# A change to a kernel

A Trainium2 kernel in raw Bass. Each change is traced through the code before it is run; then its result is given, and at the end why.

## The inputs

From the reference program:

~~~python
D_MODEL = 1024
BATCH = 1
SEQ = 512
DEPTH = 1
D_MIX = D_MODEL
HEAD_SIZE = 64
RWKV_DIM = D_MIX // 2
RWKV_HEADS = RWKV_DIM // HEAD_SIZE
POOL_DIM = D_MIX - RWKV_DIM
POOL_WINDOWS = (2, 4, 8, 16)
POOL_GROUPS = len(POOL_WINDOWS)
POOL_GROUP_DIM = POOL_DIM // POOL_GROUPS
DECAY_LORA = max(32, int(round(1.8 * D_MODEL ** 0.5 / 32)) * 32)
AAA_LORA = max(32, int(round(1.8 * D_MODEL ** 0.5 / 32)) * 32)
GATE_LORA = max(32, int(round(0.6 * D_MODEL ** 0.8 / 32)) * 32)
N_DIR = 2
RWKV_IN = 3 * RWKV_DIM + N_DIR * DECAY_LORA + N_DIR * AAA_LORA + GATE_LORA
D_IN = RWKV_IN + POOL_DIM
RWKV_SPLITS = (RWKV_DIM, 2 * RWKV_DIM, 3 * RWKV_DIM,
               3 * RWKV_DIM + N_DIR * DECAY_LORA,
               3 * RWKV_DIM + N_DIR * DECAY_LORA + N_DIR * AAA_LORA)
GN_EPS = 64e-5
RMS_EPS = 1e-5
N_KEYS = 128
N_EXPERTS = N_KEYS * N_KEYS
PEER_HEADS = 8
PEER_TOPK = 16
PEER_QDIM = 256
PEER_KHALF = PEER_QDIM // 2
PEER_BLOCK = 128
DEPTH_2 = 2
CHUNK = 64
def setup_inputs(seed=0):
    out = dict(first_inputs(seed))
    for name, value in second_inputs(seed + 1).items():
        if name != "x":
            out[name + "_2"] = value
    return out
def setup_inputs(seed=0):
    import zlib
    import numpy as np
    out = dict(_drawn_inputs(seed))
    spreads = {}
    factors = {'mem_norm_2': 8.0,
     'gla_gate_b_2': 3.506,
     'gla_out_norm_2': 13.565,
     'mem_qk_norm_2': 8.0,
     'conv_b_2': 2.848}
    for name, (base, spread) in spreads.items():
        noise = np.random.default_rng([zlib.crc32(name.encode()), seed]).standard_normal(out[name].shape)
        drawn = base * np.exp(spread * noise) if base else spread * noise
        out[name] = __import__('jax').numpy.asarray(drawn.astype(out[name].dtype))
    for name, factor in factors.items():
        out[name] = (out[name] * factor).astype(out[name].dtype)
    return out
~~~

## The kernel

This version passes the check below. Parts that the changes do not touch are left out, as marked.

~~~python
from contextlib import ExitStack
import concourse.bass as bass
from concourse import mybir
F32 = mybir.dt.float32
BF16 = mybir.dt.bfloat16
U32 = mybir.dt.uint32
I32 = mybir.dt.int32
ALU = mybir.AluOpType
ACT = mybir.ActivationFunctionType
AX = mybir.AxisListType.X
P = 128
ALIGN = 256
S = 512
ST = S // P
# ... lines 15 to 18 left out
RT = RW // P
LORA = 64
GATE = 160
POOL_WINDOWS = (2, 4, 8, 16)
# ... lines 23 to 32 left out
MEM = 256
MT = MEM // P
MEM_HEADS = 4
DH = 6
GH = 4
GK = 96
# ... lines 39 to 58 left out
class Chip:
    def __init__(self):
        self.taken, self.apart = [], []
    def semaphore(self, nc, name):
        self.taken.append(nc.alloc_semaphore(name=name))
        return self.taken[-1]
def out_ahead(nc, c, name, w, k_tiles):
    taken, c.taken = c.taken, []
    stream = out_stream(nc, c, name, w, k_tiles, 2, places(c.h, 4 * S, 2) + [None, None])
    c.apart, c.taken = c.taken, taken
    return stream
def clear_semaphores(nc, c):
    nc.clear_and_free_semaphores(c.taken)
    nc.all_engine_barrier()
    c.taken, c.apart = c.apart, []
# ... lines 74 to 112 left out
def refine_root(nc, dve, done, count, of, inv, t):
    for ins in (lambda: nc.vector.tensor_tensor(t, of, inv, ALU.mult),
                lambda: nc.vector.tensor_tensor(t, t, inv, ALU.mult),
                lambda: nc.vector.tensor_scalar(t, t, -0.5, 1.5, ALU.mult, ALU.add),
                lambda: nc.vector.tensor_tensor(inv, inv, t, ALU.mult)):
# ... lines 118 to 133 left out
class SplitWeights:
    RAW = 4
    def __init__(self, nc, c, ctx, name, w, per_piece, pieces, turn, width=P, raw=None, side=None, split=2, order=None):
# ... lines 137 to 141 left out
        self.raw = ring("raw", self.RAW) if raw is None else raw
# ... lines 143 to 178 left out
    def products(self, pe, i, b, out, x_high, x_low, rows=lambda k: P, ready=None):
        pe.wait_ge(self.low_made, i * self.turn + b + 1 + self.RAW)
        piece, s = b % self.pieces, b % self.SPLIT
        for k in range(self.per_piece):
            at = piece * self.per_piece + k
            r = slice(0, rows(at))
            if ready is not None:
# ... lines 186 to 196 left out
class LateNorm:
    def __init__(self, nc, c, name, sq, total, log, inv=None, eps=EPS, refined=False, before=None):
        ctx = self.room = ExitStack() if before is None else before.room
# ... lines 200 to 203 left out
        self.nc, self.c, self.gain, self.eps, self.refined = nc, c, name, eps, refined
        self.sq, self.total, self.log = sq, total, log
        if before is None:
# ... lines 207 to 213 left out
        self.inv = sb("inv", [P, S])[:, :] if inv is None else inv
        self.bias_set, self.high_made, self.low_made = sem("bias_set"), sem("high_made"), sem("low_made")
        self.squared, self.added, self.summed, self.rooted = sem("squared"), sem("added"), sem("summed"), sem("rooted")
# ... lines 217 to 220 left out
    def part_high(self, dve, k):
        self.nc.vector.tensor_scalar(self.high[:, k, :].bitcast(F32R), self.c.x[:, k, :], col(self.c, self.gain, k), None,
                                     ALU.mult).then_inc(self.high_made, 1)
    def part_low(self, dve, k):
        dve.wait_ge(self.high_made, k + 1)
        self.nc.vector.scalar_tensor_tensor(out=self.low[:, k, :].bitcast(F32R), in0=self.c.x[:, k, :], scalar=col(self.c, self.gain, k),
                                            in1=self.high[:, k, :], op0=ALU.mult, op1=ALU.subtract).then_inc(self.low_made, 1)
    def part_high_act(self, act, k):
        self.nc.scalar.activation(self.high[:, k, :].bitcast(F32R), self.c.x[:, k, :], ACT.Copy, scale=col(self.c, self.gain, k)).then_inc(self.high_made, 1)
    def square(self, act, k):
        if k >= 2:
            act.wait_ge(self.added, max(k - 2, 1))
        self.nc.scalar.activation(self.sq[:, k % 2, :], self.c.x[:, k, :], ACT.Square).then_inc(self.squared, 1)
    def add_square(self, dve, k):
        if k == 0:
            return
        dve.wait_ge(self.squared, k + 1)
        if k >= 2:
            dve.wait_ge(self.added, k - 1)
        before = self.total if k >= 2 else self.sq[:, 0, :]
        self.nc.vector.tensor_tensor(self.total, before, self.sq[:, k % 2, :], ALU.add).then_inc(self.added, 1)
    def sum(self, pe):
        pe.wait_ge(self.added, DT - 1)
        self.nc.tensor.matmul(self.ps[:, :], self.c.ones[:, :], self.total, start=True, stop=True).then_inc(self.summed, 1)
    def root(self, act):
        act.wait_ge(self.bias_set, 1)
        act.wait_ge(self.summed, 1)
        self.nc.scalar.activation(self.log, self.ps[:, :], ACT.Ln, scale=1.0 / D, bias=self.bias[:, 0:1]).then_inc(self.rooted, 1)
        act.wait_ge(self.rooted, 1)
        self.nc.scalar.activation(self.inv, self.log, ACT.Exp, scale=-0.5).then_inc(self.rooted, 1)
    def refine(self, dve):
        dve.wait_ge(self.rooted, 2)
        if self.refined:
            self.nc.vector.tensor_scalar(self.mean[:, :], self.ps[:, :], 1.0 / D, self.eps, ALU.mult, ALU.add).then_inc(self.refined_, 1)
            dve.wait_ge(self.refined_, 1)
            refine_root(self.nc, dve, self.refined_, 1, self.mean[:, :], self.inv, self.log)
# ... lines 257 to 305 left out
def residual_split(nc, c, name, stream, k_tiles, parts, high, low, begun=0, whole=None, rows=lambda k: P, late=None, following=None, ahead=0, store=None, shared=False):
# ... lines 307 to 310 left out
    with ExitStack() as ctx:
# ... lines 312 to 318 left out
        splits = following if following is not None and isinstance(following, SplitWeights) else None
        with nc.Block() as block:
            @block.sync
            def _(sp):
                for b in range(begun, pieces):
                    stream.load(sp, b)
                    if splits and b == pieces - 7:
                        if whole is not None:
# ... lines 327 to 334 left out
                elif following is not None:
                    for b in range(ahead):
                        following.load(sp, b)
                if store is not None:
# ... lines 339 to 350 left out
            if late or whole is not None:
                @block.scalar
                def _(act):
                    if whole is not None:
# ... lines 355 to 363 left out
            def _(dve):
                if late:
                    late.begin(dve)
                if whole is not None:
# ... lines 368 to 394 left out
            def _(pe):
# ... lines 396 to 401 left out
                for part, (k0, k1) in enumerate(spans):
                    for k in range(k0, k1):
                        if whole is not None:
# ... lines 405 to 455 left out
def feed_forward(nc, c, name, weights, down, late, conv, ff_high, ff_low, after=None, following=None, ahead=0, store=None):
# ... lines 457 to 461 left out
    with ExitStack() as ctx:
# ... lines 463 to 477 left out
        with nc.Block() as block:
            @block.sync
            def _(sp):
# ... lines 481 to 485 left out
                if following is not None:
# ... lines 487 to 490 left out
                if store is not None:
# ... lines 492 to 519 left out
            def _(act):
# ... lines 521 to 533 left out
                if after is not None:
# ... lines 535 to 539 left out
            def _(dve):
# ... lines 541 to 546 left out
                def turn_steps(i, first, last):
                    for s in range(slots):
# ... lines 549 to 554 left out
                        nc.vector.tensor_tensor(ps[s][:, :], ps[s][:, :], late.inv, ALU.mult).then_inc(scaled, 1)
# ... lines 556 to 574 left out
                if after is not None:
                    after.begin(dve)
                for j, (tile, part) in enumerate(down.order):
# ... lines 578 to 583 left out
                    if after is not None and tile < DT - 1:
# ... lines 585 to 615 left out
def mixer_in(nc, c, x_t, w, p_t, o, room, keep, pool_w, inv_count, tanh_w, ups):
# ... lines 617 to 622 left out
    with late.room, ExitStack() as ctx:
# ... lines 624 to 634 left out
        kept = c.semaphore(nc, "in_kept")
# ... lines 636 to 647 left out
        with nc.Block() as block:
            @block.sync
            def _(sp):
# ... lines 651 to 664 left out
                sp.wait_ge(late.summed, 1)
# ... lines 666 to 732 left out
            def _(dve):
# ... lines 734 to 776 left out
                for j, tile in enumerate(order):
                    i, s = j // slots, j % slots
                    weights.wait_tile(dve, i, s)
                    nc.vector.tensor_tensor(ps[s][:, :], ps[s][:, :], late.inv, ALU.mult).then_inc(scaled, 1)
# ... lines 781 to 918 left out
def mixer_gates(nc, c, p_t, tanh_w, ups, kk, lw, a, kd, gate, bonus, ahead):
    with ExitStack() as ctx:
# ... lines 921 to 925 left out
        length, inv = sb("length", [P, RT, S]), sb("inv", [P, RT, S])
        less_k_a = sb("less_k_a", [P, RT])
        sq, ksum = c.h[:, 0:RT, :], c.h[:, RT:2 * RT, :]
# ... lines 929 to 931 left out
        squared, length_summed, bounded, rooted = sem("squared"), sem("length_summed"), sem("bounded"), sem("rooted")
# ... lines 933 to 938 left out
        with nc.Block() as block:
            @block.scalar
            def _(act):
                def square(m):
                    nc.scalar.activation(sq[:, m, :], p_t[:, T_K + m, :], ACT.Square, scale=col(c, "k_k", m)).then_inc(squared, 1)
                def root(n):
                    act.wait_ge(bounded, 2 * n + 2)
                    nc.scalar.activation(half(inv, n), half(length, n), ACT.Ln).then_inc(rooted, 1)
                    act.wait_ge(rooted, 3 * n + 1)
                    nc.scalar.activation(half(inv, n), half(inv, n), ACT.Exp, scale=-0.5).then_inc(rooted, 1)
                    act.wait_ge(rooted, 3 * n + 2)
                    nc.scalar.activation(half(sq, n), half(inv, n), ACT.Square).then_inc(rooted, 1)
# ... lines 951 to 979 left out
            def _(pe):
                def length_of(m):
                    pe.wait_ge(squared, m + 1)
                    nc.tensor.matmul(pb[:, m, :], c.ones64[:, :], sq[:, m, :], start=True, stop=True).then_inc(length_summed, 1)
# ... lines 984 to 1012 left out
            def _(dve):
# ... lines 1014 to 1025 left out
                def refine(n):
                    t = half(sq, n)
                    dve.wait_ge(rooted, 3 * n + 3)
                    nc.vector.scalar_tensor_tensor(out=t, in0=half(length, n), scalar=-0.5, in1=t, op0=ALU.mult, op1=ALU.mult).then_inc(stepped, 1)
                    for m in (2 * n, 2 * n + 1):
                        nc.vector.scalar_tensor_tensor(out=kk[:, m, :], in0=p_t[:, T_K + m, :], scalar=col(c, "k_k", m), in1=inv[:, m, :],
# ... lines 1032 to 1056 left out
def norm_and_out(nc, c, name, forward, backward, gate, bonus, y_high, y_low, w_out, late, following):
# ... lines 1058 to 1062 left out
    with ExitStack() as ctx:
# ... lines 1064 to 1070 left out
        sq, log, inv, step = (sb(x, [P, 2, S]) for x in ("sq", "log", "inv", "step"))
# ... lines 1072 to 1074 left out
        eps_set, centre_made, centred, squared, spread, rooted = (
            sem(x) for x in ("eps_set", "centre_made", "centred", "squared", "spread", "rooted"))
# ... lines 1077 to 1080 left out
        with nc.Block() as block:
# ... lines 1082 to 1100 left out
            def _(pe):
# ... lines 1102 to 1106 left out
                def variance(m):
                    pe.wait_ge(squared, m + 1)
                    if m >= 2:
                        pe.wait_ge(refined, 3 * (m - 2) + 1)
                    nc.tensor.matmul(var[:, m % 2, :], c.ones64[:, :], sq[:, m % 2, :], start=True, stop=True).then_inc(spread, 1)
# ... lines 1112 to 1150 left out
            def _(act):
                def square(m):
# ... lines 1153 to 1155 left out
                    nc.scalar.activation(sq[:, m % 2, :], dev[:, m % 2, :], ACT.Square).then_inc(squared, 1)
                def root(m):
# ... lines 1158 to 1162 left out
                    nc.scalar.activation(inv[:, m % 2, :], log[:, m % 2, :], ACT.Exp, scale=-0.5).then_inc(rooted, 1)
                    act.wait_ge(rooted, 3 * m + 2)
                    nc.scalar.activation(sq[:, m % 2, :], inv[:, m % 2, :], ACT.Square).then_inc(rooted, 1)
# ... lines 1166 to 1190 left out
            def _(dve):
                def gate_dev(m):
                    dve.wait_ge(squared, m + 1)
                    nc.vector.scalar_tensor_tensor(out=gate[:, m, :], in0=dev[:, m % 2, :], scalar=col(c, "ln_w", m),
                                                   in1=gate[:, m, :], op0=ALU.mult, op1=ALU.mult).then_inc(dev_gated, 1)
                def refine(m):
                    r, t = inv[:, m % 2, :], step[:, m % 2, :]
                    dve.wait_ge(rooted, 3 * m + 3)
                    nc.vector.scalar_tensor_tensor(out=t, in0=var[:, m % 2, :], scalar=HEAD * GN_EPS, in1=sq[:, m % 2, :],
# ... lines 1200 to 1282 left out
        nothing = lambda at: None
# ... lines 1284 to 1575 left out
def peer_scores(nc, c, weights, late, keys_t, scores, topk, ahead):
# ... lines 1577 to 1579 left out
    with ExitStack() as ctx:
# ... lines 1581 to 1587 left out
        kept = c.semaphore(nc, "wq_kept")
# ... lines 1589 to 1592 left out
        with nc.Block() as block:
# ... lines 1594 to 1615 left out
            def _(dve):
# ... lines 1617 to 1624 left out
                for j in range(tiles):
# ... lines 1626 to 1630 left out
                    nc.vector.tensor_tensor(q[:, j % slots, :], ps[j % slots][:, :], late.inv, ALU.mult).then_inc(q_ready, 1)
                    k = j - first_unit
                    if 0 <= k < DT:
                        nc.vector.scalar_tensor_tensor(out=c.h[:, k, :], in0=c.x[:, k, :], scalar=col(c, "norm2", k), in1=late.inv,
# ... lines 1635 to 1763 left out
        both = best[:, :, :].rearrange("p (h a) k -> p h a k", a=2)
# ... lines 1765 to 1808 left out
def first_choice_and_memory(nc, c, a, topk, h_n, table, ahead):
    with ExitStack() as ctx:
# ... lines 1811 to 1814 left out
        sq = sb("sq", [P, DT, MEM])
        log = sb("log", [P, MEM])
        inv = sb("inv", [P, MEM])
# ... lines 1818 to 1822 left out
        key_sq, key_log, key_inv = ([sb(f"key_{x}{n}", [P, 2, MEM]) for n in range(2)] for x in ("sq", "log", "inv"))
# ... lines 1824 to 1833 left out
        squared, summed, logged, rooted = sem("squared"), sem("summed"), sem("logged"), sem("rooted")
        root_turned, root_kept = sem("root_turned"), sem("root_kept")
        key_done, key_copied, key_rooted, key_squared, key_summed, key_logged, key_raised, key_normed, key_kept = (
            sem(f"key_{x}") for x in ("done", "copied", "rooted", "squared", "summed", "logged", "raised", "normed", "kept"))
        value_done, value_kept = sem("value_done"), sem("value_kept")
        with nc.Block() as block:
# ... lines 1840 to 1856 left out
            def _(pool):
                topk.count_ranks(nc.gpsimd)
                nc.gpsimd.memset(eps[:, :], EPS).then_inc(eps_set, 1)
                for n in range(2):
                    pool.wait_ge(rooted, 1)
                    pool.wait_ge(key_copied, n + 1)
                    nc.gpsimd.tensor_tensor(c.mem_k[n][:, :, :], c.mem_k[n][:, :, :], inv[:, :].unsqueeze(1).to_broadcast([P, 2, MEM]),
# ... lines 1864 to 1878 left out
            def _(act):
# ... lines 1880 to 1882 left out
                def square_key(n):
                    act.wait_ge(key_rooted, n + 1)
                    nc.scalar.activation(key_sq[n][:, :, :], c.mem_k[n][:, :, :], ACT.Square).then_inc(key_squared, 1)
# ... lines 1886 to 1903 left out
                for n in range(4):
                    nc.scalar.activation(sq[:, 2 * n:2 * n + 2, :], ahead.homes[n][:, :, :], ACT.Square).then_inc(squared, 1)
                for k in range(DT):
                    ahead.scale(c, 1, k).then_inc(scaled_made, 1)
                act.wait_ge(summed, 1)
# ... lines 1909 to 1911 left out
                nc.scalar.activation(inv[:, :], log[:, :], ACT.Exp, scale=-0.5).then_inc(rooted, 1)
# ... lines 1913 to 1927 left out
            def _(pe):
# ... lines 1929 to 1952 left out
                pe.wait_ge(squared, 4)
                for k in range(DT):
                    mm = nc.tensor.matmul(ps_sum[:, 0:MEM], c.ones[:, :], sq[:, k, :], start=(k == 0), stop=(k == DT - 1))
                mm.then_inc(summed, 1)
                key(1)
                pe.wait_ge(rooted, 1)
                for t in range(MT):
                    mm = nc.tensor.transpose(ps_inv[:, t, :], inv[:, t * P:(t + 1) * P], c.ident[:, :])
# ... lines 1961 to 2438 left out
                with dve.Fori(0, KEYS // per - 1) as i:
                    turn(i, False)
                turn(KEYS // per - 1, True)
                dve.wait_ge(row_summed, KEYS + 4)
                nc.vector.tensor_tensor(row_sum[:, 0, :], row_sum[:, 0, :], row_sum[:, 1, :], ALU.add).then_inc(rows_added, 1)
                dve.wait_ge(used, KEYS + SLOTS)
                for k in range(DT):
                    dve.wait_ge(row_turned, k + 1)
                    nc.vector.tensor_tensor(c.x[:, k, :], acc[k][:, :], c.x[:, k, :], ALU.add).then_inc(added, 1)
            @block.tensor
            def _(pe):
                def products(i, b, start=False, stop=False):
                    pe.wait_ge(low_made, i * BODY + b + 1 + 4)
                    pe.wait_ge(w_low_made, i * BODY + b + 1 + 2)
                    s = b % SLOTS
                    for k in range(DT):
                        mm = three_passes(nc, acc[k][:, P:S], high[:, s, k, :], low[:, s, k, :], w_high[:, s, :], w_low[:, s, :], start=start, stop=stop)
                    mm.then_inc(used, 1)
                for b in range(BODY):
                    products(0, b, start=(b == 0))
                with pe.Fori(1, KEYS // BODY - 1) as i:
                    for b in range(BODY):
                        products(i, b)
                for b in range(BODY):
                    products(KEYS // BODY - 1, b, stop=(b == BODY - 1))
                pe.wait_ge(rows_added, 1)
                for k in range(DT):
                    nc.tensor.transpose(acc[k][:, 0:P], row_sum[:, 0, k * P:(k + 1) * P], c.ident[:, :]).then_inc(row_turned, 1)
def diff_attention(nc, c, qk, v, strips, lam, mem_k, mem_v, projection):
    heads = [("diff", h) for h in range(DH)] + [("mem", t) for t in range(MEM_HEADS // 2)]
    items = [(kind, h, at) for kind, h in heads for at in range(ST)]
    n_items = len(items)
    logs = 4
    with ExitStack() as ctx:
        def sb(name, shape):
            return ctx.enter_context(nc.sbuf_tensor(f"da_{name}", shape, F32))
        def sem(name):
            return c.semaphore(nc, f"da_{name}")
        logits = sb("logits", [P, logs, 2, S])
        least = sb("least", [P, 2, 2])
        sums = sb("sums", [P, 2, 2])
        per = sb("per", [P, 2, 2])
        weights_t = sb("weights_t", [P, 2, ST, P])
        out = sb("out", [P, S])
        sq = sb("sq", [P, S])
        inv = sb("inv", [P, S])
        gain = sb("gain", [P, 1])
        none = sb("none", [P, MEM])
        vz = sb("vz", [P, MT, MEM_HEADS, P])
        ps = [[ctx.enter_context(nc.psum_tensor(f"da_ps{a}{b}", [P, S], F32)) for b in range(2)] for a in range(2)]
        pt = [ctx.enter_context(nc.psum_tensor(f"da_pt{a}", [P, ST, P], F32)) for a in range(2)]
        po = [ctx.enter_context(nc.psum_tensor(f"da_po{a}", [P, S], F32)) for a in range(2)]
        made, zeroed, placed = sem("constants_made"), sem("zeroed"), sem("memory_values_placed")
        scored, biased, raised, inverted, second_made, weighed = (sem(n) for n in ("scored", "biased", "raised", "inverted", "second_made", "weighed"))
        turned, kept, summed = sem("turned"), sem("kept"), sem("summed")
        taken, squared, normed, logged, rooted, finished = (sem(n) for n in ("taken", "squared", "normed", "logged", "rooted", "finished"))
        def width(i):
            kind, _, at = items[i]
            return (at + 1) * P if kind == "diff" else MEM
        def blocks(i):
            if items[i][0] == "diff":
                return [(kt, 0, kt * P) for kt in range(items[i][2] + 1)]
            return [(2 * j + kt, j, kt * P) for j in range(2) for kt in range(MT)]
        def head_behind(s, lag):
            i = s - lag
            return i // ST if 0 <= i < n_items and i % ST == ST - 1 else None
        def diff_behind(s, lag):
            n = head_behind(s, lag)
            return n if n is not None and n < DH else None
        steps = n_items + 8
        with nc.Block() as block:
            @block.sync
            def _(sp):
                for b in range(2):
                    projection.load(sp, b)
            @block.gpsimd
            def _(pool):
                nc.gpsimd.memset(none[:, :], 0.0).then_inc(zeroed, 1)
                nc.gpsimd.memset(vz[:, :, :, :], 0.0).then_inc(zeroed, 1)
                pool.wait_ge(zeroed, 2)
# ... lines 2519 to 2524 stand in the diff
                    kind, h, at = items[i]
                    here = slice(at * P, (at + 1) * P)
                    if i >= 2:
                        pe.wait_ge(biased, 2 * (i - 1))
                    for j in range(2):
                        rows = slice(j * HEAD, (j + 1) * HEAD)
                        if kind == "diff":
                            queries, keys = qk[rows, h, here], qk[rows, DH + h, 0:width(i)]
                        else:
                            queries, keys = qk[rows, 2 * DH + h, here], mem_k[rows, h, :]
                        nc.tensor.matmul(ps[i % 2][j][:, 0:width(i)], queries, keys, start=True, stop=True).then_inc(scored, 1)
                def turn(i):
                    pe.wait_ge(weighed, i + 1)
                    if i >= 2:
                        pe.wait_ge(kept, i - 1)
                    for place, j, k in blocks(i):
                        mm = nc.tensor.transpose(pt[i % 2][:, place, :], logits[:, i % logs, j, k:k + P], c.ident[:, :])
                    mm.then_inc(turned, 1)
                def add_values(i):
                    kind, h, at = items[i]
                    pe.wait_ge(kept, i + 1)
                    if at == 0 and i // ST >= 2:
                        pe.wait_ge(logged, i // ST - 1)
                    if i == DH * ST:
                        pe.wait_ge(placed, MEM_HEADS)
                    mine = blocks(i)
                    for n, (place, j, k) in enumerate(mine):
                        values = v[:, k // P, h * P:(h + 1) * P] if kind == "diff" else vz[:, k // P, 2 * h + j, :]
                        mm = nc.tensor.matmul(po[i // ST % 2][:, at * P:(at + 1) * P], values, weights_t[:, i % 2, place, :],
                                              start=(n == 0), stop=(n == len(mine) - 1))
# ... lines 2555 to 2560 stand in the diff
                        score(s)
                    if 0 <= s - 3 < n_items:
                        turn(s - 3)
                    if 0 <= s - 4 < n_items:
                        add_values(s - 4)
                    if diff_behind(s, 6) is not None:
                        length(diff_behind(s, 6))
            @block.vector
            def _(dve):
                def bias(i, j):
                    kind, h, at = items[i]
                    n = width(i)
                    dve.wait_ge(scored, 2 * i + j + 1)
                    if i >= logs:
                        dve.wait_ge(turned, i - logs + 1)
                    by = strips[:, h, S - n:S] if kind == "diff" else none[:, :]
                    nc.vector.tensor_tensor_reduce(out=logits[:, i % logs, j, 0:n], in0=ps[i % 2][j][:, 0:n], in1=by, scale=1.0, scalar=-NEG,
                                                   op0=ALU.add, op1=ALU.min, accum_out=least[:, i % 2, j:j + 1]).then_inc(biased, 1)
                def invert(i):
                    dve.wait_ge(raised, 2 * i + 2)
                    nc.vector.reciprocal(per[:, i % 2, :], sums[:, i % 2, :]).then_inc(inverted, 1)
                def second(i):
                    dve.wait_ge(inverted, i + 1)
                    if items[i][0] == "mem":
                        return
                    mine = logits[:, i % logs, 1, 0:width(i)]
                    nc.vector.tensor_scalar(mine, mine, per[:, i % 2, 1:2], lam[:, 0:1], ALU.mult, ALU.mult).then_inc(second_made, 1)
                def weigh(i):
                    n, both = width(i), logits[:, i % logs, :, 0:width(i)]
                    if items[i][0] == "mem":
                        nc.vector.tensor_tensor(both, both, per[:, i % 2, :].unsqueeze(2).to_broadcast([P, 2, n]), ALU.mult).then_inc(weighed, 1)
                        return
                    dve.wait_ge(second_made, i + 1)
                    nc.vector.scalar_tensor_tensor(out=both[:, 0, :], in0=both[:, 0, :], scalar=per[:, i % 2, 0:1], in1=both[:, 1, :],
# ... lines 2595 to 2605 stand in the diff
                for s in range(steps):
                    if s == DH * ST:
                        dve.wait_ge(zeroed, 2)
                    if s < n_items:
                        bias(s, 0)
                    if 0 <= s - 1 < n_items:
                        invert(s - 1)
                    if s < n_items:
                        bias(s, 1)
                    if 0 <= s - 1 < n_items:
                        second(s - 1)
                    if diff_behind(s, 5) is not None:
# ... lines 2618 to 2625 stand in the diff
                    mine = logits[:, i % logs, j, 0:width(i)]
                    act.wait_ge(biased, 2 * i + j + 1)
                    nc.scalar.activation(mine, mine, ACT.Exp, scale=-1.0, bias=least[:, i % 2, j:j + 1], accum_out=sums[:, i % 2, j:j + 1]).then_inc(raised, 1)
                def keep(i):
                    act.wait_ge(turned, i + 1)
                    if i >= 2:
                        act.wait_ge(summed, i - 1)
# ... lines 2633 to 2640 stand in the diff
                    act.wait_ge(logged, h + 1)
                    nc.scalar.activation(inv[:, :], sq[:, :], ACT.Exp, scale=-0.5).then_inc(rooted, 1)
                def take_memory(t):
                    act.wait_ge(summed, (DH + t + 1) * ST)
                    nc.scalar.activation(c.y[:, DH + t, :], po[(DH + t) % 2][:, :], ACT.Copy).then_inc(taken, 1)
                nc.scalar.preload_act_table_set("natural_log_exp_and_others")
                act.wait_ge(made, 2)
                for s in range(steps):
                    if s < n_items:
                        raise_(s, 0)
                        raise_(s, 1)
                    if 0 <= s - 3 < n_items:
                        keep(s - 3)
                    h = head_behind(s, 5)
                    if h is not None:
                        square(h) if h < DH else take_memory(h - DH)
                    if diff_behind(s, 6) is not None:
                        root(diff_behind(s, 6))
def memory_attention(nc, c, name, q, k, v, tile_at, r, projection):
    with ExitStack() as ctx:
        def sb(name_, shape):
            return ctx.enter_context(nc.sbuf_tensor(f"{name}_{name_}", shape, F32))
        def sem(name_):
            return c.semaphore(nc, f"{name}_{name_}")
        vz = sb("vz", [P, MT, MEM_HEADS, P])
        w = sb("w", [P, 2, 2, MEM])
        low = sb("low", [P, 2, 2])
        sums = sb("sums", [P, 2, 2])
        w_t = sb("w_t", [P, 2, 4, P])
        ps = [ctx.enter_context(nc.psum_tensor(f"{name}_ps{a}", [P, 2, S], F32)) for a in range(2)]
        pt = [ctx.enter_context(nc.psum_tensor(f"{name}_pt{a}", [P, 4, P], F32)) for a in range(2)]
        po = [ctx.enter_context(nc.psum_tensor(f"{name}_po{a}", [P, S], F32)) for a in range(2)]
        spread = sem("v_spread")
        placed = sem("v_placed")
        scored = sem("scored")
        maxed = sem("maxed")
        raised = sem("raised")
        inverted = sem("inverted")
        weighed = sem("weighed")
        turned = sem("turned")
        kept = sem("kept")
        summed = sem("summed")
        steps = [(t, s) for t in range(2) for s in range(ST)]
        n_steps = len(steps)
        with nc.Block() as block:
            @block.sync
            def _(sp):
                for b in range(2):
                    projection.load(sp, b)
            @block.gpsimd
            def _(pool):
                nc.gpsimd.memset(vz[:, :, :, :], 0.0).then_inc(spread, 1)
                pool.wait_ge(spread, 1)
                for h in range(MEM_HEADS):
                    at = h % 2 * HEAD
                    nc.gpsimd.tensor_copy(vz[:, :, h, at:at + HEAD], v[:, :, h * HEAD:(h + 1) * HEAD]).then_inc(placed, 1)
                for n in range(2 * GH):
                    nc.gpsimd.tensor_tensor(c.y[0:GK, n, :], c.y[0:GK, n, :], r[0:GK, n, :], ALU.mult)
            @block.tensor
            def _(pe):
                for i in range(n_steps + 2):
                    if i < n_steps:
                        t, s = steps[i]
                        if i >= 2:
                            pe.wait_ge(raised, 2 * (i - 1))
                        for h in range(2):
                            rows = slice(h * HEAD, (h + 1) * HEAD)
                            mm = nc.tensor.matmul(ps[i % 2][:, h, 0:MEM], q[rows, t, s * P:(s + 1) * P], k[rows, t, :], start=True, stop=True)
                        mm.then_inc(scored, 1)
                    if i >= 2:
                        j = i - 2
                        t, s = steps[j]
                        pe.wait_ge(kept, j + 1)
                        pe.wait_ge(placed, MEM_HEADS)
                        for n in range(4):
                            h, kt = n // 2, n % 2
                            mm = nc.tensor.matmul(po[t][:, s * P:(s + 1) * P], vz[:, kt, 2 * t + h, :], w_t[:, j % 2, n, :],
                                                  start=(n == 0), stop=(n == 3))
                        mm.then_inc(summed, 1)
                    if 1 <= i <= n_steps:
# ... lines 2721 to 2743 left out
            def _(act):
                nc.scalar.preload_act_table_set("natural_log_exp_and_others")
                for i in range(n_steps + 1):
# ... lines 2747 to 2753 left out
                    if i:
                        j = i - 1
                        act.wait_ge(turned, j + 1)
                        if j >= 2:
                            act.wait_ge(summed, j - 1)
                        nc.scalar.activation(w_t[:, j % 2, :, :], pt[j % 2][:, :, :], ACT.Copy).then_inc(kept, 1)
                for t in range(2):
                    act.wait_ge(summed, (t + 1) * ST)
                    nc.scalar.activation(c.y[:, tile_at + t, :], po[t][:, :], ACT.Copy)
# ... lines 2763 to 2771 left out
def project_diff(nc, c, a, stream, begun, qk, v, strips, lam):
# ... lines 2773 to 2776 left out
    with ExitStack() as ctx:
# ... lines 2778 to 2783 left out
        turned = sb("bias_turned", [P, DH, S])
        head_inv = sb("head_inv", [P, 2, S])
        hot = sb("bias_hot", [BUCKETS, far])
        line = sb("bias_line", [DH, far])
        flip = sb("bias_flip", [P, P])
        tab = sb("bias_table", [BUCKETS, DH])
        small = sb("small", [P, 32])
        gain, head_gain, pair = small[:, 0:DT], small[:, 8:11], small[:, 11:13]
# ... lines 2792 to 2795 left out
        scratch = nc.dram_tensor("bias_scratch", [DH, far], F32).ap()
# ... lines 2797 to 2801 left out
        squared, summed, totalled, rooted, stepped, root_made = (sem(n) for n in ("squared", "summed", "totalled", "rooted", "stepped", "root_made"))
# ... lines 2803 to 2810 left out
        with nc.Block() as block:
            @block.sync
            def _(sp):
# ... lines 2814 to 2821 left out
                source = bass.AP(tensor=scratch.tensor, offset=0, ap=[[1, P], [far, DH], [1, S]])
# ... lines 2823 to 2836 left out
            def _(act):
# ... lines 2838 to 2853 left out
                for k in range(DT):
                    nc.scalar.activation(high[:, k, :].bitcast(F32R), c.x[:, k, :], ACT.Copy, scale=gain[:, k:k + 1]).then_inc(x_high, 1)
                for k in range(DT):
                    if k >= 2:
                        act.wait_ge(summed, 2 * max(k - 2, 1))
                    nc.scalar.activation(sq_x[:, k % 2, :], c.x[:, k, :], ACT.Square).then_inc(squared, 1)
                    nc.scalar.activation(sq_w[:, k % 2, :], c.x[:, k, :], ACT.Square, scale=col(c, "norm_f", k)).then_inc(squared, 1)
# ... lines 2861 to 2872 left out
                for j in range(tiles):
# ... lines 2874 to 2876 left out
                    nc.scalar.activation(head_sq[:, j % 2, :], qk[:, j, :], ACT.Square).then_inc(head_squared, 1)
# ... lines 2878 to 2883 left out
            def _(dve):
                def x_part(k):
                    dve.wait_ge(x_high, k + 1)
                    nc.vector.scalar_tensor_tensor(out=low[:, k, :].bitcast(F32R), in0=c.x[:, k, :], scalar=gain[:, k:k + 1], in1=high[:, k, :],
                                                   op0=ALU.mult, op1=ALU.subtract).then_inc(x_low, 1)
                def add_squares(k):
                    dve.wait_ge(squared, 2 * k + 2)
                    if k >= 2:
                        dve.wait_ge(summed, 2 * (k - 1))
                    for sq, total in ((sq_x, sum_x), (sq_w, sum_w)):
                        nc.vector.tensor_tensor(total, total if k >= 2 else sq[:, 0, :], sq[:, k % 2, :], ALU.add).then_inc(summed, 1)
# ... lines 2895 to 2897 left out
                def head_scale(j):
                    dve.wait_ge(head_rooted, j + 1)
                    g = head_gain[:, 0:1] if j < DH else head_gain[:, 1:2] if j < 2 * DH else head_gain[:, 2:3]
# ... lines 2901 to 2906 left out
                nc.vector.tensor_tensor(gain, col(c, "norm_f", 0, DT), col(c, "attn0", 0, DT), ALU.mult).then_inc(constant, 1)
# ... lines 2908 to 2921 left out
                for k in range(1, DT):
# ... lines 2923 to 2926 left out
                    if k in (5, 6):
                        dve.wait_ge(looked_up, k - 4)
                        if k == 5:
                            nc.vector.tensor_copy(line[:, 0:S], lengths[0][0:DH, :]).then_inc(line_made, 1)
                        else:
                            nc.vector.tensor_copy(line[:, S:far], lengths[1][0:DH, 0:P]).then_inc(line_made, 1)
# ... lines 2933 to 2941 left out
                for u in range(units):
                    if first_flip < u <= first_flip + DH:
# ... lines 2944 to 2960 left out
                dve.wait_ge(strip_kept, DH)
# ... lines 2962 to 2964 left out
            def _(pe):
# ... lines 2966 to 3011 left out
                nc.tensor.matmul(lengths[0][0:DH, :], tab[:, :], hot[:, 0:S], start=True, stop=True).then_inc(looked_up, 1)
                nc.tensor.matmul(lengths[1][0:DH, 0:P], tab[:, :], hot[:, S:far], start=True, stop=True).then_inc(looked_up, 1)
                for u in range(2, units):
                    tile(u) if u < tiles else values(u - tiles)
                    if u == 3:
                        pe.wait_ge(line_made, 2)
                        pe.wait_ge(summed, 2 * (DT - 1))
# ... lines 3019 to 3030 left out
                    if first_flip <= u < first_flip + DH:
# ... lines 3032 to 3039 left out
def gla_attention(nc, c, qk, v, r, log_a, output_gates, late):
    chunks = S // GC
    steps = chunks - 1
    with ExitStack() as ctx:
# ... lines 3044 to 3062 left out
        sq = sb("sq", [GK, 2, S])
        inv = sb("inv", [GK, S])
# ... lines 3065 to 3067 left out
        po = [ctx.enter_context(nc.psum_tensor(f"gla_po{n}", [P, S], F32)) for n in range(2)]
# ... lines 3069 to 3074 left out
        gate_bank = po + [spare] * (2 * GH - 2)
        out_bank = lambda h, a: po[a] if h + 1 < GH else (spare, po[0])[a]
# ... lines 3077 to 3082 left out
        summed, gaps = sem("decays_summed"), sem("decays_left")
# ... lines 3084 to 3088 left out
        squared, normed, logged, rooted = sem("squared"), sem("normed"), sem("logged"), sem("rooted")
        y_made = sem("y_made")
        pool_met, dve_met = sem("pool_wait_met"), sem("vector_wait_met")
        with nc.Block() as block:
# ... lines 3093 to 3113 left out
            def _(dve):
# ... lines 3115 to 3121 left out
                def decays(h):
                    if h:
                        dve.wait_ge(decay_made, h)
                    nc.vector.tensor_tensor_scan(g[:, :], restart[:, :], log_a[0:GK, h, :], 0.0, ALU.mult, ALU.add).then_inc(summed, 1)
                    dve.wait_ge(summed, h + 1)
# ... lines 3127 to 3167 left out
                def finish(h):
                    dve.wait_ge(rooted, h + 1)
                    for a in range(2):
                        nc.vector.scalar_tensor_tensor(out=c.y[0:GK, h * 2 + a, :], in0=out_bank(h, a)[0:GK, :], scalar=col(c, "gla_out", a, parts=GK),
                                                       in1=inv[:, :], op0=ALU.mult, op1=ALU.mult).then_inc(y_made, 1)
                def keep_gates(n):
                    dve.wait_ge(output_gates.used, n + 1)
                    nc.vector.tensor_tensor(r[0:GK, n, :], gate_bank[n][0:GK, :], late.inv[0:GK, :], ALU.mult).then_inc(gates_kept, 1)
# ... lines 3176 to 3192 left out
                for s in range(GH + 1):
# ... lines 3194 to 3211 left out
                    if s:
                        finish(s - 1)
            @block.scalar
            def _(act):
                def raise_(h):
                    act.wait_ge(summed, h + 1)
# ... lines 3218 to 3230 left out
                def root(h):
                    for a in range(2):
# ... lines 3233 to 3235 left out
                        nc.scalar.activation(sq[:, a, :], out_bank(h, a)[0:GK, :], ACT.Square).then_inc(squared, 1)
# ... lines 3237 to 3241 left out
                    nc.scalar.activation(inv[:, :], pn, ACT.Ln, scale=1.0 / GV, bias=c.eps[0:GK, 0:1]).then_inc(logged, 1)
                    act.wait_ge(logged, h + 1)
                    nc.scalar.activation(inv[:, :], inv[:, :], ACT.Exp, scale=-0.5).then_inc(rooted, 1)
# ... lines 3245 to 3264 left out
            def _(pe):
# ... lines 3266 to 3318 left out
                def lengths(h):
                    pe.wait_ge(squared, 2 * h + 2)
# ... lines 3321 to 3324 left out
                    for a in range(2):
                        mm = nc.tensor.matmul(pn, c.ones[0:GK, 0:GK], sq[:, a, :], start=(a == 0), stop=(a == 1))
# ... lines 3327 to 3477 left out
def project_gla(nc, c, a, stream, begun, late, output_gates, qk, v, r, mem_q, log_a):
# ... lines 3479 to 3490 left out
    with ExitStack() as ctx:
# ... lines 3492 to 3512 left out
        with nc.Block() as block:
# ... lines 3514 to 3527 left out
            def _(act):
# ... lines 3529 to 3554 left out
                for j in range(2):
                    act.wait_ge(kept, first_mq + j + 1)
                    nc.scalar.activation(head_sq[:, j, :], mem_q[:, j, :], ACT.Square).then_inc(head_squared, 1)
# ... lines 3558 to 3565 left out
            def _(dve):
                def keep(u):
# ... lines 3568 to 3570 left out
                    bank, inv = ps[u % ring][0:m, :], late.inv[0:m, :]
                    if kind == "gq":
                        nc.vector.scalar_tensor_tensor(out=qk[0:m, n, :], in0=bank, scalar=float(GK) ** -0.5, in1=inv, op0=ALU.mult, op1=ALU.mult).then_inc(kept, 1)
                    else:
                        out = {"gl": low_rank[:, :], "mq": mem_q[:, n % 2, :], "gk": qk[0:m, GH + n % GH, :]}[kind]
                        nc.vector.tensor_tensor(out, bank, inv, ALU.mult).then_inc(kept, 1)
# ... lines 3577 to 3607 left out
            def _(pe):
# ... lines 3609 to 3638 left out
                for u in range(units):
# ... lines 3640 to 3642 left out
                    if u == 2:
                        pe.wait_ge(late.rooted, 2)
                        for t in range(ST):
                            mm = nc.tensor.transpose(late.ps[:, t * P:(t + 1) * P], late.inv[:, t * P:(t + 1) * P], c.ident[:, :])
# ... lines 3647 to 3660 left out
def attention_layer(nc, c, a, layer, stream, late=None):
    with ExitStack() as ctx:
# ... lines 3663 to 3665 left out
        if layer == 0:
            qk = sb("qk", [P, 14, S])
            strips = sb("strips", [P, DH, S])
# ... lines 3669 to 3761 left out
def shape_constants(np):
    t = np.arange(S)
    inv = [1.0 / (np.clip(t + w // 2, 0, S) - np.clip(t - w // 2, 0, S)) for w in POOL_WINDOWS]
# ... lines 3765 to 3770 left out
    return {"inv_count": np.stack(inv).astype(np.float32),
# ... lines 3772 to 3784 left out
~~~

## The check

Each version is built for the chip and then run in the instruction-level simulator with its race detector on. The run must end, and the outputs must be finite and agree with the reference within bounds. A version can fail by a data race, a semaphore race, a deadlock, NaN or inf, wrong values, a read of memory that it has not written, or a refusal by the build. The simulator fills memory that was never written with NaN and refuses most reads of bytes that still belong to an earlier tile.

## Change 1, to the kernel above

~~~diff
--- before.py
+++ after.py
@@ -2519,6 +2519,9 @@
                 for h in range(MEM_HEADS):
                     at = h % 2 * HEAD
                     nc.gpsimd.tensor_copy(vz[:, :, h, at:at + HEAD], mem_v[:, :, h * HEAD:(h + 1) * HEAD]).then_inc(placed, 1)
+                for h in range(DH):
+                    pool.wait_ge(rooted, h + 1)
+                    nc.gpsimd.tensor_tensor(c.y[:, h, :], out[:, :], inv[:, :], ALU.mult).then_inc(finished, 1)
             @block.tensor
             def _(pe):
                 def score(i):
@@ -2555,6 +2558,7 @@
                     mm.then_inc(summed, 1)
                 def length(h):
                     pe.wait_ge(squared, h + 1)
+                    pe.wait_ge(taken, h + 1)
                     nc.tensor.matmul(po[h % 2][:, :], c.ones[:, :], sq[:, :], start=True, stop=True).then_inc(normed, 1)
                 for s in range(steps):
                     if s < n_items:
@@ -2595,11 +2599,9 @@
                                                    op0=ALU.mult, op1=ALU.add).then_inc(weighed, 1)
                 def take_out(h):
                     dve.wait_ge(summed, (h + 1) * ST)
-                    nc.vector.tensor_copy(out[:, :], po[h % 2][:, :]).then_inc(taken, 1)
-                def finish(h):
-                    dve.wait_ge(rooted, h + 1)
-                    nc.vector.scalar_tensor_tensor(out=c.y[:, h, :], in0=out[:, :], scalar=gain[:, 0:1], in1=inv[:, :],
-                                                   op0=ALU.mult, op1=ALU.mult).then_inc(finished, 1)
+                    if h:
+                        dve.wait_ge(finished, h)
+                    nc.vector.tensor_scalar(out[:, :], po[h % 2][:, :], gain[:, 0:1], None, ALU.mult).then_inc(taken, 1)
                 nc.vector.memset(c.eps[:, 0:1], EPS).then_inc(made, 1)
                 nc.vector.tensor_scalar(gain[:, :], col(c, "diff_out"), 1.0 - LAM_INIT, None, ALU.mult).then_inc(made, 1)
                 dve.wait_ge(made, 2)
@@ -2618,8 +2620,6 @@
                         take_out(diff_behind(s, 5))
                     if 0 <= s - 1 < n_items:
                         weigh(s - 1)
-                    if diff_behind(s, 7) is not None:
-                        finish(diff_behind(s, 7))
             @block.scalar
             def _(act):
                 def raise_(i, j):
@@ -2633,8 +2633,8 @@
                     n = len(blocks(i))
                     nc.scalar.activation(weights_t[:, i % 2, 0:n, :], pt[i % 2][:, 0:n, :], ACT.Copy).then_inc(kept, 1)
                 def square(h):
-                    act.wait_ge(taken, h + 1)
-                    nc.scalar.activation(sq[:, :], out[:, :], ACT.Square).then_inc(squared, 1)
+                    act.wait_ge(summed, (h + 1) * ST)
+                    nc.scalar.activation(sq[:, :], po[h % 2][:, :], ACT.Square).then_inc(squared, 1)
                 def root(h):
                     act.wait_ge(normed, h + 1)
                     nc.scalar.activation(sq[:, :], po[h % 2][:, :], ACT.Ln, scale=1.0 / P, bias=c.eps[:, 0:1]).then_inc(logged, 1)
~~~

### Trace

1. The diff, hunk by hunk.
 - Pool: after the `vz` copies, six new trips wait on `rooted` and multiply `out` by `inv` into `c.y[:, h, :]`, raising `finished`.
 - PE: `length` gains a wait on `taken`.
 - DVE: `finish` goes, and with it DVE's wait on `rooted`. `take_out` waits on `finished`, multiplies by `gain` and writes `out`.
 - DVE loop: the lag-7 call goes.
 - ACT: `square` waits on `summed` and reads `po[h % 2]` instead of `out`.

2. Operands and values. The Pool operation names `c.y`, `out` and `inv`. `out` and `inv` come from `nc.sbuf_tensor`, and memory attention's Pool code already writes `c.y`, so no PSUM operand reaches GpSimd. `tensor_scalar(..., gain[:, 0:1], None, ALU.mult)` has one PSUM tensor and a pointer scalar. Before, y = (o · gain) · inv with the squares taken from o. Now `out` holds o · gain, the squares still come from raw o in `po`, and Pool applies `inv`. The result agrees to rounding. `gain` is made before `dve.wait_ge(made, 2)`, which precedes every `take_out`.

3. Does the new chain lock? `take_out(h)` needs `finished` ≥ h, which is Pool's product h−1, which needs `rooted` ≥ h.
 - Head 0: last item 3. `take_out` and `square` fall at s = 8, `length` and `root` at s = 9. `take_out(0)` skips the wait.
 - Head 1: `take_out(1)` at s = 12 needs `finished` 1, which comes from `root(0)` at s = 9.
 - Head 5: `take_out(5)` at s = 28 needs `finished` 5, from `root(4)` at s = 25.
 `length(h)` at s = 4h + 9 waits for `taken` h+1 and `squared` h+1, both given at s = 4h + 8. ACT's `root(h)` at s = 4h + 9 first runs `raise_(s, ...)`, which needs `bias(s, ...)`; DVE reaches those after `take_out(h)`, with nothing depending on `root(h)`. Pool finishes its `placed` copies before its first `rooted` wait, so memory head 6 is not held back. No cycle is found.

4. Is `inv` overwritten under Pool? `root(h)`'s Exp follows `normed` h+1, given by `length(h)`, which waits `taken` h+1. That increment follows `dve.wait_ge(finished, h)`. Pool's read for h−1 is therefore complete. The added PE wait closes this. `out` is protected by the same `finished` wait, and Pool's read of `out` comes after `rooted` h+1, hence after `taken` h+1.

5. `sq`: `square(h)` no longer waits for DVE, so does it strike an older reader? PE's read in `length(h-1)` is behind `normed` h, which ACT waited for in `root(h-1)`. The Exp of `root(h-1)` reads `sq` earlier on ACT's own queue, which the Trainium skill's PSUM page calls strict FIFO. That alone is not a completion fence. The old code had the same write-after-read shape on DVE: `take_out(h)` overwrote `out` after `finish(h-1)` read it. Here `raise_` and `keep` also stand between the two ACT instructions, with waits on other engines. No finding on this pair.

6. Semaphore `taken` has two writers: six increments from DVE, then two from ACT's `take_memory`. Could an ACT increment meet PE's wait for 6? `take_memory(0)` is at s = 32. ACT has by then passed `root(5)` at s = 29, which waits `normed` 6, produced by `length(5)` after `taken` 6. The ACT increments cannot come early. `rooted` and `finished` have one writer each, ACT and Pool.

7. `po` bank reuse. `length(h)` overwrites `po[h % 2]` with `start=True`; both readers must be done. `pe.wait_ge(squared, h + 1)` covers ACT and the new `pe.wait_ge(taken, h + 1)` covers DVE. `add_values` of head h ≥ 2 waits `logged` h−1, the log of head h−2, which follows that `length`. Head 6 waits `logged` 5 and head 7 waits `logged` 6. Writes against reads are ordered.

8. What orders the two readers of `po[h % 2]` against each other? DVE has `dve.wait_ge(summed, (h + 1) * ST)` and `finished`; ACT has `act.wait_ge(summed, (h + 1) * ST)`. For h = 0 both wait for 4 on `summed`, and both read all 128 partitions of one `[P, S]` fp32 tensor, 2048 bytes, one bank. The deleted `act.wait_ge(taken, h + 1)` was the order, and the deleted read of `out` had kept ACT off the bank. The Trainium skill's PSUM page says that two different engines on one bank and quadrant collide, and that ScalarE-read against VectorE-read is included, with wrong data for colliding readers.

9. Could the surrounding instructions order them anyway? At s = 8, ACT's `raise_(8, 1)` waits `biased` 18, from `bias(8, 1)`, which DVE issues before `second(7)` and `take_out(0)`. After it ACT does `keep(5)`, needing `turned` 6, and then `square(0)`. Nothing there waits on an instruction at or after `take_out(0)`. In the other direction DVE never waits on `squared`. In time: after `bias(8, 1)` DVE runs `second(7)` over 512 columns and then the 512-column `take_out`; ACT runs a 128-column Exp and a 256-column copy and then the 512-column Square. The windows plausibly overlap, with several hundred ns each. The same pair recurs at s = 12 to 28; from head 1, `finished` only delays DVE and does not order it after `squared`.

10. Weighing. The products, counts and buffers hold. The one fault is the unordered ACT and DVE reads of one PSUM bank, possible on every diff head from head 0. Whether the detector counts two reads is the remaining doubt. `gate_dev` in the printed code waits `squared` before reading `dev`, which ACT also only reads in `square`; that fits such pairs being kept apart, though the home of `dev` is left out. The forecast is a PSUM bank conflict, first at `square(0)` against `take_out(0)`.

Verdict before the run: it fails with a data race (chance of passing: 27 in 100).

### Result

The version failed with a data race.

~~~text
PsumBankConflict: PSUM bank conflict (core 0): Activation READ(da_po0) and the earlier DVE READ(da_po0) both use PSUM bank 6, partitions 0-31, and nothing orders them: the earlier instruction is DVE instruction #2769 and engine Activation is only synchronized with DVE instructions through #2767.
Prior Instruction I-19419 : DVE TensorScalarPtr wait:S[da_summed]>=4 out=[dt.float32@da_out_set:[[512, 128], [1, 512]]] in=[dt.float32@da_po0_set:[[512, 128], [1, 512]], dt.float32@da_gain_set:[[1, 128], [1, 1]]] op0=AluOpType.mult reverse0=False op1=AluOpType.bypass reverse1=False apply_transpose=False is_tensor_scalar_addr=False is_scalar_tensor_tensor=False is_tensor_tensor_scan=False negate_second_output=False  update:S[da_taken]++1
Current Instruction I-19761 : ACT Activation wait:S[da_summed]>=4 out=[dt.float32@da_sq_set:[[512, 128], [1, 512]]] in=[dt.float32@da_po0_set:[[512, 128], [1, 512]], 0, 1, 0] func=ActivationFunctionType.Square  update:S[da_squared]++1
~~~

## Why change 1 failed

Another version passed the same check. Against the failing version:

~~~diff
--- before.py
+++ after.py
@@ -2633,7 +2633,7 @@
                     n = len(blocks(i))
                     nc.scalar.activation(weights_t[:, i % 2, 0:n, :], pt[i % 2][:, 0:n, :], ACT.Copy).then_inc(kept, 1)
                 def square(h):
-                    act.wait_ge(summed, (h + 1) * ST)
+                    act.wait_ge(taken, h + 1)
                     nc.scalar.activation(sq[:, :], po[h % 2][:, :], ACT.Square).then_inc(squared, 1)
                 def root(h):
                     act.wait_ge(normed, h + 1)
~~~

The edit moves `square(h)` from `out` to `po[h % 2]`, which `take_out(h)` also reads. Its wait changes from `act.wait_ge(taken, h + 1)` to `act.wait_ge(summed, (h + 1) * ST)`. `take_out(0)` also waits for `summed` ≥ 4, so PE's fourth increment releases both engines.

The message names this pair: DVE I-19419 and Activation I-19761 on `da_po0`, bank 6, partitions 0-31. Activation is ordered only through DVE #2767, while `take_out(0)` is #2769. Likely #2767 is `bias(8, 1)`, met through `biased` ≥ 18 in `raise_(8, 1)`, with `second(7)` between. In the passing kernel ACT read `out` in SBUF after `taken`, so only DVE touched the bank then.

The repair restores `act.wait_ge(taken, h + 1)`. That increment sits on the DVE read itself, so Square starts after it completes: a cure, and no cycle, since `take_out(h)` waits only for PE's sums up to head h and for Pool's product of head h−1, and neither needs `square(h)`.

The deciding rule is the message's and the Trainium skill's PSUM page's: two engines on one bank and quadrant must be ordered, reads included. That page measured ScalarE-read with VectorE-read raising `PSUM_COLLISION` and returning wrong data, so a chip is harmed when the two overlap. This kernel on a chip: not run.

The trace in hindsight. Step 8 decided it: it found the deleted `taken` wait, the shared `summed` threshold and the two readers of one full bank. Step 9 showed that `biased` ≥ 18 reaches only the DVE instruction two before `take_out(0)`, which agrees with the message's #2767 against #2769. 

Two doubts are settled: the checker counts a read against a read, and the first pair is on head 0. Step 10's comparison with `gate_dev` rested on left-out lines and was marked so. Step 9's estimate that the windows overlap in time was a guess that the outcome did not need. The repaired version's pass agrees with steps 3, 4, 6 and 7 on the remaining order in the simulator. It does not test step 5, because the restored `taken` wait, through `finished` and `rooted`, also orders `square(h)` after the Exp of `root(h-1)`.

To carry over. When an engine's read is moved from an SBUF copy to the PSUM bank behind it, check that a completion wait still orders it against the other engine reading that bank; waiting on the same producer orders neither reader.
